# Group-norm mean removal folded into the value tokens of the RWKV branch, with constant setup, solver right-hand sides and waits rearranged

A Trainium2 kernel in raw Bass, reviewed for correctness before it was run.

## The reference

~~~python
import math
import jax, jax.numpy as jnp
from jax import lax
import numpy as np
D_MODEL = 1024
BATCH = 1
SEQ = 256
DEPTH = 1
MIX_WIDTH = D_MODEL
HEAD_DIM = 64
RWKV_WIDTH = MIX_WIDTH // 2
RWKV_HEADS = RWKV_WIDTH // HEAD_DIM
MOBA_WIDTH = MIX_WIDTH - RWKV_WIDTH
MOBA_HEADS = MOBA_WIDTH // HEAD_DIM
DECAY_LORA = 64
ICLR_LORA = 64
GATE_LORA = 128
DECAY_SCALE = math.exp(-0.5)
GN_EPS = 64e-5
MOBA_BLOCK = 256
MOBA_TOPK = 3
MOBA_Q_CHUNK = 32
MEM_LEN = 256
XATTN_HEADS = 4
XATTN_HEAD_DIM = D_MODEL // XATTN_HEADS
D_FF = 4 * D_MODEL
NORM_EPS = 1e-6
RWKV_IN = 3 * RWKV_WIDTH + DECAY_LORA + ICLR_LORA + GATE_LORA
MOBA_IN = 3 * MOBA_WIDTH
IN_WIDTH = RWKV_IN + MOBA_IN
kernel_name = "hymba_rwkv7_moba_xattn_sqrelu"
def rms_norm(x, g):
    xf = x.astype(jnp.float32)
    y = xf * lax.rsqrt(jnp.mean(xf * xf, axis=-1, keepdims=True) + NORM_EPS)
    return y * g.astype(jnp.float32)
def rwkv7_time_mix(z, mu, w0, w_up, a0, a_up, g_up, k_k, k_a, r_k, ln_w, ln_b):
    z = z.astype(jnp.float32)
    B, T, _ = z.shape
    H, N = RWKV_HEADS, HEAD_DIM
    z_prev = jnp.pad(z, ((0, 0), (1, 0), (0, 0)))[:, :-1]
    z = z + (z_prev - z) * mu
    r, k, v, wd, ad, gd = jnp.split(
        z, [RWKV_WIDTH, 2 * RWKV_WIDTH, 3 * RWKV_WIDTH,
            3 * RWKV_WIDTH + DECAY_LORA, 3 * RWKV_WIDTH + DECAY_LORA + ICLR_LORA], axis=-1)
    decay = jnp.exp(-DECAY_SCALE * jax.nn.sigmoid(w0 + jnp.tanh(wd) @ w_up))
    a = jax.nn.sigmoid(a0 + ad @ a_up)
    g = jax.nn.sigmoid(gd) @ g_up
    kk = k * k_k
    k = k * (1.0 + (a - 1.0) * k_a)
    hd = lambda t: t.reshape(B, T, H, N)
    r, k, v, decay, a, kk = hd(r), hd(k), hd(v), hd(decay), hd(a), hd(kk)
    kk = kk / jnp.maximum(jnp.sqrt(jnp.sum(kk * kk, axis=-1, keepdims=True)), 1e-12)
    def step(S, inp):
        r_t, w_t, k_t, v_t, kk_t, a_t = inp
        sa = jnp.einsum('bhvk,bhk->bhv', S, -kk_t)
        S = (S * w_t[:, :, None, :] + sa[..., None] * (kk_t * a_t)[:, :, None, :]
             + v_t[..., None] * k_t[:, :, None, :])
        y = jnp.einsum('bhvk,bhk->bhv', S, r_t)
        return S, y
    tm = lambda t: jnp.swapaxes(t, 0, 1)
    S0 = jnp.zeros((B, H, N, N), jnp.float32)
    _, ys = lax.scan(step, S0, (tm(r), tm(decay), tm(k), tm(v), tm(kk), tm(a)))
    y = tm(ys)
    m = jnp.mean(y, axis=-1, keepdims=True)
    var = jnp.mean((y - m) ** 2, axis=-1, keepdims=True)
    y = ((y - m) * lax.rsqrt(var + GN_EPS)).reshape(B, T, RWKV_WIDTH) * ln_w + ln_b
    bonus = jnp.sum(r * k * r_k, axis=-1, keepdims=True) * v
    return (y + bonus.reshape(B, T, RWKV_WIDTH)) * g
def moba_attention(q, k, v):
    B, T, _ = q.shape
    H, D, BLK, QC = MOBA_HEADS, HEAD_DIM, MOBA_BLOCK, MOBA_Q_CHUNK
    Tp = ((T + BLK - 1) // BLK) * BLK
    nb = Tp // BLK
    nc = Tp // QC
    pad = lambda t: jnp.pad(t, ((0, 0), (0, Tp - T), (0, 0))).reshape(B, Tp, H, D).transpose(0, 2, 1, 3)
    q, k, v = pad(q), pad(k), pad(v)
    kb = k.reshape(B, H, nb, BLK, D)
    vb = v.reshape(B, H, nb, BLK, D)
    kmean = jnp.mean(kb.astype(jnp.float32), axis=3)
    gate = jnp.einsum('bhtd,bhnd->bhtn', q.astype(jnp.float32), kmean)
    own = jnp.arange(Tp) // BLK
    past = jnp.arange(nb)[None, :] < own[:, None]
    gate = jnp.where(past, gate, -jnp.inf)
    n_sel = min(MOBA_TOPK, nb)
    _, idx = lax.top_k(gate, n_sel)
    valid = idx < own[None, None, :, None]
    scale = HEAD_DIM ** -0.5
    chunk = lambda t: jnp.moveaxis(t.reshape(B, H, nc, QC, *t.shape[3:]), 2, 0)
    gather = jax.vmap(jax.vmap(lambda t, i: t[i]))
    def attend(args):
        c, q_c, idx_c, val_c = args
        q0 = c * QC
        ob = q0 // BLK
        k_own = lax.dynamic_index_in_dim(kb, ob, axis=2, keepdims=False)
        v_own = lax.dynamic_index_in_dim(vb, ob, axis=2, keepdims=False)
        k_sel = gather(kb, idx_c)
        v_sel = gather(vb, idx_c)
        s_sel = jnp.einsum('bhqd,bhqnkd->bhqnk', q_c, k_sel).astype(jnp.float32) * scale
        s_sel = jnp.where(val_c[..., None], s_sel, -jnp.inf).reshape(B, H, QC, n_sel * BLK)
        s_own = jnp.einsum('bhqd,bhkd->bhqk', q_c, k_own).astype(jnp.float32) * scale
        qpos = q0 + jnp.arange(QC)
        kpos = ob * BLK + jnp.arange(BLK)
        s_own = jnp.where(kpos[None, :] <= qpos[:, None], s_own, -jnp.inf)
        p = jax.nn.softmax(jnp.concatenate([s_sel, s_own], axis=-1), axis=-1)
        p_sel = p[..., :n_sel * BLK].reshape(B, H, QC, n_sel, BLK)
        p_own = p[..., n_sel * BLK:]
        return (jnp.einsum('bhqnk,bhqnkd->bhqd', p_sel, v_sel.astype(jnp.float32))
                + jnp.einsum('bhqk,bhkd->bhqd', p_own, v_own.astype(jnp.float32)))
    outs = lax.map(attend, (jnp.arange(nc), chunk(q), chunk(idx), chunk(valid)))
    out = jnp.moveaxis(outs, 0, 2).reshape(B, H, Tp, D)[:, :, :T]
    return out.transpose(0, 2, 1, 3).reshape(B, T, MOBA_WIDTH)
def memory_cross_attention(u, m, w_q, w_kv, w_o):
    B, T, _ = u.shape
    q = (u @ w_q).reshape(B, T, XATTN_HEADS, XATTN_HEAD_DIM)
    k, v = jnp.split(m @ w_kv, 2, axis=-1)
    k = k.reshape(B, MEM_LEN, XATTN_HEADS, XATTN_HEAD_DIM)
    v = v.reshape(B, MEM_LEN, XATTN_HEADS, XATTN_HEAD_DIM)
    s = jnp.einsum('bthd,bmhd->bhtm', q, k).astype(jnp.float32) * (XATTN_HEAD_DIM ** -0.5)
    p = jax.nn.softmax(s, axis=-1)
    o = jnp.einsum('bhtm,bmhd->bthd', p, v.astype(jnp.float32)).reshape(B, T, D_MODEL)
    return o @ w_o
def setup_inputs(seed: int = 0) -> dict:
    key = jax.random.key(seed)
    ks = jax.random.split(key, 26)
    L = DEPTH
    f32 = jnp.float32
    nrm = lambda k, shape, s: jax.random.normal(k, shape, f32) * s
    return {
        "x": nrm(ks[0], (BATCH, SEQ, D_MODEL), 1.0),
        "mem": nrm(ks[1], (BATCH, MEM_LEN, D_MODEL), 1.0),
        "norm_mix": 1.0 + nrm(ks[2], (L, D_MODEL), 0.02),
        "w_in": nrm(ks[3], (L, D_MODEL, IN_WIDTH), D_MODEL ** -0.5),
        "rwkv_mu": jax.random.uniform(ks[4], (L, RWKV_IN), f32),
        "rwkv_w0": jax.random.uniform(ks[5], (L, RWKV_WIDTH), f32, -3.0, 1.0),
        "rwkv_w_up": nrm(ks[6], (L, DECAY_LORA, RWKV_WIDTH), 0.1 * DECAY_LORA ** -0.5),
        "rwkv_a0": nrm(ks[7], (L, RWKV_WIDTH), 0.1),
        "rwkv_a_up": nrm(ks[8], (L, ICLR_LORA, RWKV_WIDTH), 0.1 * ICLR_LORA ** -0.5),
        "rwkv_g_up": nrm(ks[9], (L, GATE_LORA, RWKV_WIDTH), GATE_LORA ** -0.5),
        "rwkv_k_k": 0.85 + nrm(ks[10], (L, RWKV_WIDTH), 0.02),
        "rwkv_k_a": 1.0 + nrm(ks[11], (L, RWKV_WIDTH), 0.02),
        "rwkv_r_k": nrm(ks[12], (L, RWKV_HEADS, HEAD_DIM), 0.1),
        "rwkv_ln_w": 1.0 + nrm(ks[13], (L, RWKV_WIDTH), 0.02),
        "rwkv_ln_b": nrm(ks[14], (L, RWKV_WIDTH), 0.01),
        "w_mix_out": nrm(ks[15], (L, MIX_WIDTH, D_MODEL), MIX_WIDTH ** -0.5),
        "norm_xattn": 1.0 + nrm(ks[16], (L, D_MODEL), 0.02),
        "norm_mem": 1.0 + nrm(ks[17], (L, D_MODEL), 0.02),
        "w_xq": nrm(ks[18], (L, D_MODEL, D_MODEL), D_MODEL ** -0.5),
        "w_xkv": nrm(ks[19], (L, D_MODEL, 2 * D_MODEL), D_MODEL ** -0.5),
        "w_xo": nrm(ks[20], (L, D_MODEL, D_MODEL), D_MODEL ** -0.5),
        "norm_ffn": 1.0 + nrm(ks[21], (L, D_MODEL), 0.02),
        "w_ff1": nrm(ks[22], (L, D_MODEL, D_FF), D_MODEL ** -0.5),
        "w_ff2": nrm(ks[23], (L, D_FF, D_MODEL), D_FF ** -0.5),
        "norm_final": 1.0 + nrm(ks[24], (D_MODEL,), 0.02),
    }
def reference(x, mem, norm_mix, w_in, rwkv_mu, rwkv_w0, rwkv_w_up, rwkv_a0, rwkv_a_up,
              rwkv_g_up, rwkv_k_k, rwkv_k_a, rwkv_r_k, rwkv_ln_w, rwkv_ln_b, w_mix_out,
              norm_xattn, norm_mem, w_xq, w_xkv, w_xo, norm_ffn, w_ff1, w_ff2, norm_final):
    h = x.astype(jnp.float32)
    for l in range(DEPTH):
        u = rms_norm(h, norm_mix[l])
        z = u @ w_in[l]
        y_rwkv = rwkv7_time_mix(z[..., :RWKV_IN], rwkv_mu[l], rwkv_w0[l], rwkv_w_up[l],
                                rwkv_a0[l], rwkv_a_up[l], rwkv_g_up[l], rwkv_k_k[l],
                                rwkv_k_a[l], rwkv_r_k[l], rwkv_ln_w[l], rwkv_ln_b[l])
        q, k, v = jnp.split(z[..., RWKV_IN:], 3, axis=-1)
        y_moba = moba_attention(q, k, v)
        h = h + jnp.concatenate([y_rwkv, y_moba], axis=-1) @ w_mix_out[l]
        h = h + memory_cross_attention(rms_norm(h, norm_xattn[l]), rms_norm(mem, norm_mem[l]),
                                       w_xq[l], w_xkv[l], w_xo[l])
        a = jnp.square(jax.nn.relu(rms_norm(h, norm_ffn[l]) @ w_ff1[l]))
        h = h + a @ w_ff2[l]
    return rms_norm(h, norm_final).astype(x.dtype)
_drawn_inputs = setup_inputs
def setup_inputs(seed=0):
    import zlib
    import numpy as np
    out = dict(_drawn_inputs(seed))
    spreads = {}
    factors = {'norm_mix': 3.729,
     'rwkv_w_up': 8.0,
     'rwkv_a0': 3.055,
     'rwkv_a_up': 3.557,
     'rwkv_k_k': 200.0,
     'rwkv_k_a': 6.699,
     'rwkv_ln_w': 49.143,
     'rwkv_ln_b': 172.425,
     'norm_xattn': 8.0,
     'norm_mem': 8.0,
     'norm_ffn': 16.98,
     'norm_final': 23.547}
    for name, (base, spread) in spreads.items():
        noise = np.random.default_rng([zlib.crc32(name.encode()), seed]).standard_normal(out[name].shape)
        drawn = base * np.exp(spread * noise) if base else spread * noise
        out[name] = __import__('jax').numpy.asarray(drawn.astype(out[name].dtype))
    for name, factor in factors.items():
        out[name] = (out[name] * factor).astype(out[name].dtype)
    return out
~~~

## The kernel before

This version passed the check below.

Parts that the change does not touch are left out, as marked.

~~~python
import math
from contextlib import ExitStack
import concourse.bass as bass
from concourse import mybir
D, T, M = 1024, 256, 256
KT = D // 128
RW, NH, HD = 512, 8, 64
NP = RW // 128
CH, BLK = 32, 16
NCH = T // CH
NG, NU = 4, 16
DECAY = math.exp(-0.5)
GN_EPS, NORM_EPS = 64e-5, 1e-6
XH, XD = 4, 256
NF = 8
NT = T // 128
NRAW, NSPLIT = 3, 3
NEG = -1e30
PARAMS = [("norm_mix", 8), ("norm_mem", 8), ("norm_xattn", 8), ("norm_ffn", 8), ("norm_final", 8),
          ("rwkv_mu", 14), ("rwkv_w0", 4), ("rwkv_a0", 4), ("rwkv_k_k", 4), ("rwkv_k_a", 4),
          ("rwkv_r_k", 4), ("rwkv_ln_w", 4), ("rwkv_ln_b", 4)]
ROW = {}
for _n, _c in PARAMS:
    ROW[_n] = sum(c for _, c in ROW.values()), _c
NROW = sum(c for _, c in PARAMS)
# ... lines 26 to 43 left out
UNITS = units()
# ... lines 45 to 47 left out
OUTS = []
# ... lines 49 to 51 left out
OUT_OF_HALF = {_s: _o for _o, _x in enumerate(OUTS) for _s in range(_x[1], _x[2] + 1)}
FIRST = {_x[3]: _o for _o, _x in reversed(list(enumerate(OUTS)))}
KIND = {_x[3]: [_o for _o, _y in enumerate(OUTS) if _y[3] == _x[3]] for _x in OUTS}
LAST = {_x[3]: _o for _o, _x in enumerate(OUTS)}
QUARTERS = []
# ... lines 57 to 73 left out
BEGUN, DONE = {}, {}
# ... lines 75 to 77 left out
ENDS = {DONE[_x[2]]: _o for _o, _x in enumerate(OUTS)}
AFTER = {_q + 1: _o for _q, _o in ENDS.items()}
def nth(o):
    return sum(x[3] == OUTS[o][3] for x in OUTS[:o])
def build(nc, io, out):
    f32, f32r = mybir.dt.float32, mybir.dt.float32r
    ALU, ACT, AX = mybir.AluOpType, mybir.ActivationFunctionType, mybir.AxisListType
    ctx = ExitStack()
    with ctx:
        def sb(name, shape, dt=f32):
            return ctx.enter_context(nc.sbuf_tensor(name, shape, dt))
        def sem(name):
            return ctx.enter_context(nc.semaphore(name))
# ... lines 91 to 110 left out
        small = sb("small", [128, 16])
        s0 = sb("s0", [128, NP, T])
        s1 = sb("s1", [128, NP, T])
        s2 = sb("s2", [128, NP, T])
        s3 = sb("s3", [128, NP, T])
        s4 = sb("s4", [128, NP, T])
        AR = sb("AR", [128, NP, NT, 2, 128])
        btok = sb("btok", [128, NT, RW])
        U = sb("U", [128, 2 * NH, 128])
        X = sb("X", [128, 4, 512])
        neu = sb("neu", [128, 5, 4, 128])
        pend = sb("pend", [128, NP, NCH])
        par = sb("par", [128, NROW])
        onemu = sb("onemu", [128, 14])
        ident = sb("ident", [128, 128])
        ones = sb("ones", [128, 128])
        hblock = sb("hblock", [128, 128])
        masks = sb("masks", [128, 5, CH])
        causal = sb("causal", [128, 384])
        ind = sb("ind", [128, 32])
        sel = sb("sel", [128, 128])
        side = sb("side", [128, 2])
        eye = sb("eye", [128, HD])
        eps = sb("eps", [128, 2])
        row_sum = sb("row_sum", [128, 4])
        one_k_a = sb("one_k_a", [128, NP])
        ktok, vtok = by_token(zT[:, 4:8, :]), by_token(zT[:, 0:4, :])
        prow = prob[:, 0, 0:128]
        stage = [xval, by_token(xkey[:, :, :])]
        reset = flat(X[:, :, :])[:, 0:NP * T]
        whole = flat(X[:, :, :])[:, 1024:1024 + 5 * 128].rearrange("p (m c) -> p m c", m=5)
        halves = flat(neu[:, 4, :, :])[:, 0:5 * 2 * CH].rearrange("p (m a t) -> p m a t", m=5, a=2)
        PHI = flat(X[:, :, :])[:, 0:6 * 256].rearrange("p (c h k) -> p c h k", c=6, h=NP)
        powers = [flat(neu[:, i, :, :]).rearrange("p (u t) -> p u t", u=NU) for i in range(5)]
# ... lines 145 to 162 left out
        bank = [ctx.enter_context(nc.psum_tensor(f"bank{i}", [128, 512], f32)) for i in range(8)]
# ... lines 164 to 179 left out
        act_hidden, dve_hidden, act_part, dve_add, dve_square = sem("act_hidden"), sem("dve_hidden"), sem("act_part"), sem("dve_add"), sem("dve_square")
        dve_shift, act_gates, pe_lora, act_lora = sem("dve_shift"), sem("act_gates"), sem("pe_lora"), sem("act_lora")
        dve_sums, act_exp = sem("dve_sums"), sem("act_exp")
        act_kk, pe_kk, dve_kk, act_kkroot, dve_kkinv = sem("act_kk"), sem("pe_kk"), sem("dve_kk"), sem("act_kkroot"), sem("dve_kkinv")
        pe_spread, dve_kk_all, dve_A, dve_B = sem("pe_spread"), sem("dve_kk_all"), sem("dve_A"), sem("dve_B")
        dve_keys, dve_reads = sem("dve_keys"), sem("dve_reads")
        pe_bonus, dve_bonus = sem("pe_bonus"), sem("dve_bonus")
        pe_btok, act_btok, dve_ktok, pe_vtok, act_vtok = sem("pe_btok"), sem("act_btok"), sem("dve_ktok"), sem("pe_vtok"), sem("act_vtok")
        pe_mats, dve_mats, dve_side, dve_blocks = sem("pe_mats"), sem("dve_mats"), sem("dve_side"), sem("dve_blocks")
        pe_join, act_join, dve_inverse = sem("pe_join"), sem("act_join"), sem("dve_inverse")
        pe_right, act_right = sem("pe_right"), sem("act_right")
        pe_solve, act_solve, dve_solve = sem("pe_solve"), sem("act_solve"), sem("dve_solve")
        pe_outq, act_out, dve_q = sem("pe_outq"), sem("act_out"), sem("dve_q")
        pe_phi, dve_decay, dve_phi, act_source = sem("pe_phi"), sem("dve_decay"), sem("dve_phi"), sem("act_source")
        pe_psi, pe_state, dve_state = sem("pe_psi"), sem("pe_state"), sem("dve_state")
        pe_states_out, dve_states_out = sem("pe_states_out"), sem("dve_states_out")
        pe_mean, dve_center, act_dev = sem("pe_mean"), sem("dve_center"), sem("act_dev")
        pe_var, act_std, dve_std = sem("pe_var"), sem("act_std"), sem("dve_std")
        pe_norm, dve_norm, pe_gate, act_gate, dve_gate = (
            sem(n) for n in ("pe_norm", "dve_norm", "pe_gate", "act_gate", "dve_gate"))
        pe_scores, dve_scores, act_prob, dve_prob = sem("pe_scores"), sem("dve_scores"), sem("act_prob"), sem("dve_prob")
        pe_pair, dve_pair, act_pair, dve_weigh = sem("pe_pair"), sem("dve_pair"), sem("act_pair"), sem("dve_weigh")
        pe_flip, act_flip, pe_mix_v, act_mix_v, dve_mix_v = (
            sem(n) for n in ("pe_flip", "act_flip", "pe_mix_v", "act_mix_v", "dve_mix_v"))
        pe_turn, act_turn, pe_values, act_values, dve_values = (
            sem(n) for n in ("pe_turn", "act_turn", "pe_values", "act_values", "dve_values"))
        dve_ln_b, gain_in, pe_resid, act_resid = sem("dve_ln_b"), sem("gain_in"), sem("pe_resid"), sem("act_resid")
        pe_acc, dve_h, act_hsum, dve_hsum, act_hroot = (
            sem(n) for n in ("pe_acc", "dve_h", "act_hsum", "dve_hsum", "act_hroot"))
        dve_hgain, dve_hinv, act_final, dve_final = sem("dve_hgain"), sem("dve_hinv"), sem("act_final"), sem("dve_final")
        def gain(name, k):
            return par[:, ROW[name][0] + k:ROW[name][0] + k + 1]
        def pair(x):
            return x.rearrange("p (a t) -> p a t", a=2)
        def quad(x):
# ... lines 215 to 219 left out
        def rows(h):
            return slice(HD * (h % 2), HD * (h % 2) + HD)
        def cols(h):
            return slice(HD * h, HD * h + HD)
        def unit_of(g, j):
            return g // 2, 4 * (g % 2) + j
        def tokens_of(n):
            return slice(128 * n, 128 * n + 128)
        def source(c):
# ... lines 229 to 250 left out
        def _(sp):
# ... lines 252 to 255 left out
            for half in range(2):
                c, k = slice(512 * half, 512 * half + 512), slice(4 * half, 4 * half + 4)
                sp.dma_start(stage[0][:, :, c], x[:, :, c]).then_inc(x_in[half], 16)
                sp.dma_start(first_to[:, k, :], first[:, k, UNITS[0][3]:UNITS[0][3] + 256]).then_inc(first_in[half], 16)
            def load_unit(u):
                what, src, r, c, _ = UNITS[u]
# ... lines 262 to 290 left out
            sp.wait_ge(out_done, 64)
        @block.gpsimd
        def _(pool):
            n = [0]
# ... lines 295 to 297 left out
                pool.wait_ge(pool_link, n[0])
            def select(ap, pattern, base, cm, op=ALU.is_ge, fill=0.0):
                link(nc.gpsimd.affine_select(out=ap, in_=ap, compare_op=op, fill=fill, base=base,
                                             pattern=pattern, channel_multiplier=cm))
            link(nc.gpsimd.memset(ident[:, :], 0.0))
            select(ident[:, :], [[-1, 128]], 0, 1, ALU.not_equal, 1.0)
            nc.gpsimd.memset(eps[:, 0:1], NORM_EPS)
            nc.gpsimd.memset(ones[:, :], 1.0 / D).then_inc(pool_const, 1)
            for t, v in ((hblock, 1.0 / HD), (ind, 0.0), (sel, 0.0), (causal, 0.0)):
                nc.gpsimd.memset(t[:], v)
            nc.gpsimd.memset(reset, 1.0)
            nc.gpsimd.memset(whole[:, :, :], 1.0)
            link(nc.gpsimd.memset(eps[:, 1:2], GN_EPS))
            nc.gpsimd.memset(ind[:, 0:2], 1.0)
            link(nc.gpsimd.memset(reset.rearrange("p (c t) -> p c t", t=CH)[:, :, 0:1], 0.0))
            hb = hblock[:, :].rearrange("p (b k) -> p b k", b=2)
            select(hb, [[-HD, 2], [0, HD]], 0, 1)
            select(hb, [[HD, 2], [0, HD]], HD - 1, -1)
            select(ind[:, 0:2], [[-HD, 2]], 0, 1)
            select(ind[:, 0:2], [[HD, 2]], HD - 1, -1)
            for p in range(NP):
                select(sel[32 * p:32 * p + 32, :].rearrange("p (e k) -> p e k", e=2), [[-1, 2], [0, HD]], 0, 1,
                       ALU.not_equal, 1.0)
            for part in range(4):
                m = whole[:, part, :]
                select(m, [[1, 128]], 0 if part % 2 else -1, -1)
                select(m.rearrange("p (c r) -> p c r", r=CH), [[-CH, 128 // CH], [0, CH]], 0, 1)
            m = whole[:, 4, :]
            select(m, [[1, 128]], -1, -1)
            mb = m.rearrange("p (c r) -> p c r", r=BLK)
            select(mb, [[-BLK, 128 // BLK], [0, BLK]], 0, 1)
            select(mb, [[BLK, 128 // BLK], [0, BLK]], BLK - 1, -1)
            link(nc.gpsimd.tensor_tensor(whole[:, 0, :], whole[:, 0, :], whole[:, 4, :], ALU.subtract))
            link(nc.gpsimd.tensor_tensor(halves.rearrange("p m a t -> p m (a t)"), whole[:, :, 0:2 * CH],
                                         whole[:, :, 2 * CH:4 * CH], ALU.add))
            link(nc.gpsimd.tensor_tensor(masks[:, :, :], halves[:, :, 0, :], halves[:, :, 1, :], ALU.add))
            nc.gpsimd.affine_select(out=causal[:, 0:128], in_=causal[:, 0:128], compare_op=ALU.is_ge, fill=NEG, base=0,
                                    pattern=[[-1, 128]], channel_multiplier=1)
            nc.gpsimd.affine_select(out=causal[:, 128:384], in_=causal[:, 128:384], compare_op=ALU.is_ge, fill=NEG, base=128,
                                    pattern=[[-1, 256]], channel_multiplier=1).then_inc(pool_const, 1)
            pool.wait_ge(dve_q, 4)
            pool.dma_start(gate_up, io["rwkv_g_up"].rearrange("l r c -> (l r) c")).then_inc(gate_in, 16)
# ... lines 340 to 356 left out
        def _(pe):
            mm, turn_op = nc.tensor.matmul, nc.tensor.transpose
            pe.wait_ge(pool_const, 1)
            at = [0]
            def quarter(q):
# ... lines 362 to 490 left out
            def params(part):
                if part == 0:
                    pe.wait_ge(mix_in, 16)
                    turn_op(B[5][:, 0:8], prow[0:8, :], ident[0:8, 0:8]).then_inc(pe_params, 1)
                else:
                    pe.wait_ge(params_in, 16 * (len(PARAMS) - 1))
                    pe.wait_ge(dve_params, 1)
                    turn_op(B[5][:, 0:NROW], prow[0:NROW, :], ident[0:NROW, 0:NROW]).then_inc(pe_params, 1)
            def load(m, q):
                if m == 0:
# ... lines 501 to 551 left out
            def spread_heads(signal):
# ... lines 553 to 555 left out
                last.then_inc(signal, 1)
            def by_pair(banks, lhs, rhs, signal):
                for p in range(NP):
                    last = mm(B[banks[p // 2]][:, (p % 2) * T:(p % 2) * T + T], lhs(p), rhs(p), start=True, stop=True)
                last.then_inc(signal, 1)
            def key_sums():
                pe.wait_ge(pool_const, 2)
                pe.wait_ge(act_kk, 1)
                pe.wait_ge(act_lora, 1)
# ... lines 565 to 567 left out
                    return
                pe.wait_ge(dve_kkinv, 1)
                spread_heads(pe_spread)
            def tokens():
                pe.wait_ge(dve_tails, 1)
                pe.wait_ge(dve_kk_all, 1)
                for src, b in ((s0, 0), (s1, 2)):
                    for n in range(NT):
                        for p in range(NP):
                            last = turn_op(B[b + n][:, tokens_of(p)], src[:, p, tokens_of(n)], ident[:, :])
                last.then_inc(pe_btok, 1)
            def vtokens():
                pe.wait_ge(dve_shift, 7)
                pe.wait_ge(act_btok, 1)
                pe.wait_ge(dve_ktok, 1)
                for n in range(NT):
                    for p in range(NP):
                        last = turn_op(B[1 + n][:, tokens_of(p)], zT[:, 8 + p, tokens_of(n)], ident[:, :])
                last.then_inc(pe_vtok, 1)
            def bonus():
                pe.wait_ge(act_btok, 1)
                pe.wait_ge(dve_ktok, 1)
                pe.wait_ge(dve_reads, 1)
                by_pair((3, 0), lambda p: hblock[:, :], lambda p: s2[:, p, :], pe_bonus)
            def chunk(c):
                return slice(CH * c, CH * c + CH)
            def mats(n, p):
                if n == 0 and p == 0:
                    pe.wait_ge(act_vtok, 1)
                    pe.wait_ge(dve_bonus, 1)
                for i, src in enumerate((s3, s4)):
                    for c, e in ((c, e) for c in range(4) for e in range(2)):
                        r, o = slice(HD * e, HD * e + HD), 128 * p + 64 * i
                        dst = B[2 * n + e][chunk(c), o:o + 64].rearrange("p (a t) -> p a t", a=2)
                        last = mm(dst, src[r, p, 128 * n + CH * c:128 * n + CH * c + CH], AR[r, p, n, :, chunk(c)],
                                  start=True, stop=True)
                if p == NP - 1:
                    last.then_inc(pe_mats, 1)
            def join(step, part):
# ... lines 607 to 609 left out
                else:
                    pe.wait_ge(act_right, 2)
                    pe.wait_ge(dve_blocks, 2)
                    pe.wait_ge(act_join, 1)
                for u in range(NH * part, NH * part + NH):
                    n, h = divmod(u, NH)
                    corner = X[:, 2 * n + h % 2, 128 * (h // 2):128 * (h // 2) + CH]
                    for c in range(4):
                        lhs, rhs = (corner, powers[3][:, u, :]) if step == 0 else (powers[2][:, u, :], powers[4][:, u, :])
                        last = mm(B[step][chunk(c), CH * u:CH * u + CH], lhs[chunk(c)], rhs[chunk(c)], start=True, stop=True)
                if part == 1:
                    last.then_inc(pe_join, 1)
            def right(g):
                pe.wait_ge(dve_mats, 1 + g // 2)
                n, first = g // 2, 4 * (g % 2)
                w = B[g][:, :].rearrange("p (j x k) -> p j x k", j=4, x=2)
                for j in range(4):
                    h = first + j
                    o = 128 * (h // 2) + 2 * CH
                    for c in range(4):
                        mm(w[chunk(c), j, 0, :], X[chunk(c), 2 * n + h % 2, o:o + CH], vtok[chunk(c), n, cols(h)],
                           start=True, stop=True)
                for j in (0, 2):
                    last = turn_op(w[:, j:j + 2, 1, :], AR[:, (first + j) // 2, n, 0, :], ident[:, :])
                last.then_inc(pe_right, 1)
            def by_chunk(b, lhs, rhs):
                for j in range(4):
                    for c in range(4):
                        last = mm(B[b][chunk(c), tokens_of(j)], lhs(j)[chunk(c)], rhs(j)[chunk(c)], start=True, stop=True)
                return last
            def solve(g):
                pe.wait_ge(dve_inverse, 1)
                pe.wait_ge(act_right, NG)
                by_chunk(g, lambda j: powers[4][:, 4 * g + j, :], lambda j: U[:, 4 * g + j, :]).then_inc(pe_solve, 1)
            def outq(n, p):
                if n == 0 and p == 0:
                    pe.wait_ge(act_solve, 2)
# ... lines 647 to 649 left out
                for c, e in tiles:
                    k = 128 * p + 3 * CH
                    mm(B[c][rows(e), o:o + CH], vtok[chunk(c), n, cols(2 * p + e)], X[chunk(c), 2 * n + e, k:k + CH],
                       start=True, stop=False)
                for half in range(2):
                    for c, e in tiles:
# ... lines 656 to 689 left out
            def state(c):
                if c == 1:
                    pe.wait_ge(act_source, 2)
                else:
                    pe.wait_ge(dve_state, c - 1)
                for h in range(NH):
                    o = 64 * (h // 2)
                    last = mm(B[c % 2][rows(h), o:o + 64], PHI[rows(h), c - 1, h // 2, :], states(c - 1)[rows(h), o:o + 64],
                              start=True, stop=True)
                last.then_inc(pe_state, 1)
            def states_out():
                pe.wait_ge(dve_state, NCH - 2)
                for p in range(NP):
                    for c, h in ((c, h) for c in range(1, NCH) for h in (2 * p, 2 * p + 1)):
                        o = T * ((h // 2) % 2) + CH * c
                        last = mm(B[h // 4][rows(h), o:o + CH], states(c - 1)[rows(h), 64 * (h // 2):64 * (h // 2) + 64],
                                  s1[rows(h), h // 2, CH * c:CH * c + CH], start=True, stop=True)
                last.then_inc(pe_states_out, 1)
            def center():
                pe.wait_ge(dve_states_out, 1)
                by_pair((2, 3), lambda p: hblock[:, :], lambda p: s0[:, p, :], pe_mean)
            def deviation():
                pe.wait_ge(act_dev, 1)
                head_sums(s1, pe_var)
            def normalize():
                pe.wait_ge(dve_std, 1)
                spread_heads(pe_norm)
            def gate():
                pe.wait_ge(gate_in, 16)
                pe.wait_ge(dve_norm, 1)
                by_pair((0, 3), lambda p: gate_up[:, tokens_of(p)], lambda p: zT[:, 13, :], pe_gate)
            def pair_scores(i):
                if i == 0:
# ... lines 723 to 809 left out
            dense(2)
            mats(0, 0)
            mats(0, 1)
            dense(1)
            mats(0, 2)
            mats(0, 3)
            dense(3)
            mats(1, 0)
            mats(1, 1)
            mats(1, 2)
            mats(1, 3)
            right(0)
            right(1)
            load(1, 2)
            dense(4)
            load(1, 3)
            right(2)
            right(3)
            dense(1)
            join(0, 0)
            join(0, 1)
            dense(2)
            join(1, 0)
            dense(3)
            pair_scores(0)
            join(1, 1)
            dense(1)
            solve(0)
            solve(1)
            solve(2)
# ... lines 840 to 877 left out
            pair_values(2)
            dense(1)
            state(3)
            dense(1)
            state(4)
            dense(1)
            state(5)
            dense(1)
            state(6)
            dense(1)
            states_out()
            dense(1)
            center()
            pair_scores(3)
            dense(2)
            deviation()
            dense(2)
            pair_flip(3)
            normalize()
            dense(3)
            pair_values(3)
            gate()
            dense(19)
            rms(2)
            dense(7)
# ... lines 903 to 931 left out
        def _(act):
            op = nc.scalar.activation
            act.wait_ge(pool_const, 1)
            op(small[:, 15:16], eps[:, 0:1], ACT.Sqrt)
            links = [0]
# ... lines 937 to 977 left out
            def hidden(o):
                n = nth(o)
                act.wait_ge(dve_square, n + 1)
                k = 4 * (n // 2 % 2) + 2 * (n % 2)
                op(op_hi[1][:, k:k + 2, :], pair(hid_sq[:, n % 2, :]), ACT.Copy).then_inc(act_hidden, 1)
            def load(m, q):
                n = 4 * m + q
# ... lines 985 to 1017 left out
            def gates():
                act.wait_ge(dve_shift, 1)
                op(zT[:, 13, :], zT[:, 13, :], ACT.Sigmoid)
                op(zT[0:64, 12, :], zT[0:64, 12, :], ACT.Tanh).then_inc(act_gates, 1)
            def rates():
                act.wait_ge(pe_lora, 1)
# ... lines 1024 to 1033 left out
            def key_sums():
                act.wait_ge(dve_shift, 3)
                for p in range(NP):
                    last = op(s4[:, p, :], zT[:, 4 + p, :], ACT.Square, scale=gain("rwkv_k_k", p))
# ... lines 1038 to 1050 left out
            def vtokens():
                act.wait_ge(pe_vtok, 1)
                act.wait_ge(dve_reads, 1)
                op(vtok[:, 0, :], B[1][:, :], ACT.Copy)
                op(vtok[:, 1, :], B[2][:, :], ACT.Copy).then_inc(act_vtok, 1)
            def right(g):
                act.wait_ge(pe_right, g + 1)
                op(U[:, 4 * g:4 * g + 4, :], quad(B[g][:, :]), ACT.Copy).then_inc(act_right, 1)
            def join():
# ... lines 1060 to 1065 left out
            def outq(part):
                act.wait_ge(pe_outq, 2)
                for c in ((0, 1), (2, 3))[part]:
                    if c >= 2:
                        act.wait_ge(dve_q, c - 1)
                    op(s0[:, :, :].rearrange("p a (n c t) -> p n a c t", n=NT, c=4)[:, :, :, c, :], by_side(B[c][:, 0:256]),
                       ACT.Copy).then_inc(act_out, 1)
            def source_out(b):
                act.wait_ge(pe_psi, 1)
                n = 512 if b < 3 else 256
                op(sources[b][:, 0:n], B[b][:, 0:n], ACT.Copy).then_inc(act_source, 1)
            def deviation():
                act.wait_ge(dve_center, 1)
                op(s1[:, :, :], s0[:, :, :], ACT.Square).then_inc(act_dev, 1)
            def deviation_root():
                act.wait_ge(pe_var, 1)
                op(hsum[:, :], B[0][:, 0:T], ACT.Sqrt, scale=1.0 / HD, bias=eps[:, 1:2]).then_inc(act_std, 1)
            def gate(b):
                act.wait_ge(dve_gate, b + 1)
                op(op_hi[0][:, 2 * b:2 * b + 2, :], s0[:, 2 * b:2 * b + 2, :], ACT.Copy).then_inc(act_gate, 1)
            def pair_scores(i):
                act.wait_ge(dve_pair, i + 1)
                for e, n in ((e, n) for e in range(2) for n in range(NT)):
                    p = prob[:, e, 128 * n:128 * n + 128 * (n + 1)]
                    last = op(p, p, ACT.Exp, bias=small[:, 2 * n + e:2 * n + e + 1],
# ... lines 1091 to 1110 left out
            def values(h):
                act.wait_ge(pe_values, h + 1)
                op(op_hi[1][:, 2 * h:2 * h + 2, :], pair(B[4][:, :]), ACT.Copy).then_inc(act_values, 1)
            def residual(i):
                n, j = divmod(i, 2)
# ... lines 1116 to 1394 left out
        def _(dve):
            tt, ts, stt, cp = (nc.vector.tensor_tensor, nc.vector.tensor_scalar,
                               nc.vector.scalar_tensor_tensor, nc.vector.tensor_copy)
            dve.wait_ge(pool_const, 1)
            links = [0]
            def link(ins):
# ... lines 1401 to 1403 left out
            def lo(s):
                dve.wait_ge(hi_done, s + 1)
                r, view = split_views(s)
                tt(view(w_lo), r, view(w_hi).bitcast(f32), ALU.subtract).then_inc(lo_done, 1)
            def follow(o):
                what, j = OUTS[o][3:5]
# ... lines 1410 to 1413 left out
            def take(o):
# ... lines 1415 to 1436 left out
                if what == "z" and n:
                    dve.wait_ge(dve_shift, n)
                if what in ("mv", "xv"):
                    values_of, m = (mval, 0) if what == "mv" else (xval, 1)
# ... lines 1441 to 1458 left out
            def shift(n, j):
                dve.wait_ge(act_rest, n + 1)
                for a in range(2):
                    t = 2 * j + a
                    last = stt(out=zT[:, t, 1:T], in0=tmp[:, 0, a * T:a * T + T - 1], scalar=gain("rwkv_mu", t),
                               in1=zT[:, t, 1:T], op0=ALU.mult, op1=ALU.add)
                last.then_inc(dve_shift, 1)
            def operand(what, j):
                dve.wait_ge(act_op, op_no(what, j) + 1)
# ... lines 1468 to 1478 left out
            def square(n):
# ... lines 1480 to 1482 left out
                x = tmp[:, n % 2, :]
                stt(out=hid_sq[:, n % 2, :], in0=x, scalar=0.0, in1=x, op0=ALU.max, op1=ALU.mult).then_inc(dve_square, 1)
            def hidden(n):
                dve.wait_ge(act_hidden, n + 1)
                k = 4 * (n // 2 % 2) + 2 * (n % 2)
                tt(op_lo[1][:, k:k + 2, :], pair(hid_sq[:, n % 2, :]), op_hi[1][:, k:k + 2, :].bitcast(f32),
                   ALU.subtract).then_inc(dve_hidden, 1)
            def params(part):
                dve.wait_ge(pe_params, part + 1)
# ... lines 1492 to 1512 left out
            def copies(half):
                for q in (2 * half, 2 * half + 1):
                    dve.wait_ge(act_op, q + 1)
                    cp(hT[:, 2 * q:2 * q + 2, :], pair(B[q][:, :])).then_inc(dve_copy, 1)
            def diagonal_of(m):
                dve.wait_ge(act_root, m + 1)
# ... lines 1519 to 1534 left out
            def sums():
                dve.wait_ge(act_lora, 1)
                dve.wait_ge(pool_const, 2)
                link(nc.vector.tensor_tensor_scan(out=flat(s1[:, :, :]), data0=reset, data1=flat(s0[:, :, :]),
                                                  initial=0.0, op0=ALU.mult, op1=ALU.add))
                tt(s0[:, :, :], s1[:, :, :], s0[:, :, :], ALU.subtract).then_inc(dve_sums, 1)
            def invert(signal):
                nc.vector.reciprocal(hsum[:, :], hsum[:, :]).then_inc(signal, 1)
# ... lines 1543 to 1548 left out
            def keys(step):
# ... lines 1550 to 1557 left out
                if step == 1:
# ... lines 1559 to 1561 left out
                    stt(out=AR[:, :, :, 0, :].rearrange("p a n t -> p (a n) t"), in0=q(s4), scalar=-1.0,
                        in1=q(s0), op0=ALU.mult, op1=ALU.mult).then_inc(dve_A, 1)
                if step == 2:
                    dve.wait_ge(act_factor, 1)
# ... lines 1566 to 1571 left out
            def reads(step):
                if step == 0:
                    dve.wait_ge(dve_shift, 5)
                    q = lambda x: x.rearrange("p a (n t) -> p (a n) t", n=NT)
                    tt(AR[:, :, :, 1, :].rearrange("p a n t -> p (a n) t"), q(zT[:, 0:4, :]), q(s2[:, :, :]), ALU.mult)\
                        .then_inc(dve_R, 1)
                if step == 1:
                    dve.wait_ge(dve_keys, 1)
                    at_end = pend[:, :, :].rearrange("p a c -> p (a c)").unsqueeze(2).to_broadcast([128, NP * NCH, CH])
                    chunks = lambda x: x[:, :, :].rearrange("p a (c t) -> p (a c) t", t=CH)
                    tt(chunks(s0), chunks(s3), at_end, ALU.mult)
                    tt(chunks(s1), chunks(s4), at_end, ALU.mult).then_inc(dve_tails, 1)
                if step == 2:
                    dve.wait_ge(dve_R, 1)
                    for p in range(NP):
                        last = stt(out=s2[:, p, :], in0=zT[:, p, :], scalar=gain("rwkv_r_k", p), in1=zT[:, 4 + p, :],
                                   op0=ALU.mult, op1=ALU.mult)
                    last.then_inc(dve_reads, 1)
            def bonus():
                dve.wait_ge(pe_bonus, 1)
                for a, b in ((0, 3), (2, 0)):
                    last = stt(out=s2[:, a:a + 2, :], in0=pair(B[b][:, :]), scalar=float(HD), in1=zT[:, 8 + a:10 + a, :],
                               op0=ALU.mult, op1=ALU.mult)
                last.then_inc(dve_bonus, 1)
            def tokens():
                dve.wait_ge(pe_btok, 1)
                dve.wait_ge(dve_reads, 1)
                cp(ktok[:, 0, :], B[2][:, :])
                cp(ktok[:, 1, :], B[3][:, :]).then_inc(dve_ktok, 1)
            def mats(n):
                of_bank = powers[0].rearrange("p (n a e) t -> p n e a t", n=NT, e=2)
                dve.wait_ge(pe_mats, n + 1)
                for e in range(2):
# ... lines 1605 to 1607 left out
                    last = tt(of_bank[:, n, e, :, :], b[:, :, 0, :],
                              masks[:, 4, :].unsqueeze(1).to_broadcast([128, NP, CH]), ALU.mult)
                last.then_inc(dve_mats, 1)
            def sides():
                dve.wait_ge(pool_const, 2)
                for b in range(2):
                    last = nc.vector.reduce_sum(
# ... lines 1615 to 1617 left out
            def blocks():
                dve.wait_ge(dve_mats, 2)
                dve.wait_ge(dve_side, 1)
                squares = lambda x: x.rearrange("p u (b t) -> p t b u", b=2)
# ... lines 1622 to 1671 left out
                              ALU.add)
                last.then_inc(dve_phi, 1)
            def state(c):
                dve.wait_ge(act_source, c % 4 + 1)
                dve.wait_ge(pe_state, c)
                tt(states(c), B[c % 2][:, 0:256], source(c), ALU.add).then_inc(dve_state, 1)
            def states_out():
                dve.wait_ge(pe_states_out, 1)
                for b in range(2):
                    y = s0[:, 2 * b:2 * b + 2, CH:T]
                    last = tt(y, pair(B[b][:, :])[:, :, CH:T], y, ALU.add)
                last.then_inc(dve_states_out, 1)
            def center():
                dve.wait_ge(dve_states_out, 1)
                dve.wait_ge(pe_mean, 1)
                for b in range(2):
                    y = s0[:, 2 * b:2 * b + 2, :]
                    last = stt(out=y, in0=pair(B[2 + b][:, :]), scalar=-1.0, in1=y, op0=ALU.mult, op1=ALU.add)
                last.then_inc(dve_center, 1)
            def deviation():
                dve.wait_ge(act_std, 1)
                invert(dve_std)
            def normalize():
                dve.wait_ge(pe_norm, 1)
                dve.wait_ge(dve_ln_b, NP)
                for p in range(NP):
                    last = stt(out=s0[:, p, :], in0=B[p][:, 0:T],
                               scalar=gain("rwkv_ln_w", p), in1=s0[:, p, :], op0=ALU.mult, op1=ALU.mult)
                link(last)
                tt(s0[:, :, :], s0[:, :, :], s2[:, :, :], ALU.add).then_inc(dve_norm, 1)
            def gate(b):
                dve.wait_ge(dve_norm, 1)
                dve.wait_ge(pe_gate, 1)
                y = s0[:, 2 * b:2 * b + 2, :]
                tt(y, pair(B[(0, 3)[b]][:, :]), y, ALU.mult).then_inc(dve_gate, 1)
            def gate_lo(b):
                dve.wait_ge(act_gate, b + 1)
                tt(op_lo[0][:, 2 * b:2 * b + 2, :], s0[:, 2 * b:2 * b + 2, :],
                   op_hi[0][:, 2 * b:2 * b + 2, :].bitcast(f32), ALU.subtract).then_inc(dve_gate, 1)
            def pair_scores(i):
                dve.wait_ge(pe_pair, i + 1)
# ... lines 1713 to 1728 left out
            def pair_values(i):
                dve.wait_ge(act_mix_v, i + 1)
                tt(op_lo[0][:, 4 + i, :], B[5][:, 0:T], op_hi[0][:, 4 + i, :].bitcast(f32), ALU.subtract).then_inc(dve_mix_v, 1)
            def scores(h):
                dve.wait_ge(pe_scores, h + 1)
                if h:
                    dve.wait_ge(pe_turn, h)
                link(ts(xprob, pair(B[4][:, :]), XD ** -0.5, None, ALU.mult))
                nc.vector.reduce_max(small[:, 0:2], xprob, AX.X, negate=True).then_inc(dve_scores, 1)
            def weigh(h):
                dve.wait_ge(act_prob, h + 1)
# ... lines 1740 to 1879 left out
            state(2)
            take(16)
            state(3)
            lo(35)
            lo(36)
            state(4)
            state(5)
            state(6)
            lo(37)
            states_out()
            pair_values(2)
            lo(38)
            center()
            pair_scores(3)
            take(17)
            pair_weigh(3)
            deviation()
            lo(39)
            take(18)
            normalize()
            lo(40)
            lo(41)
            take(19)
            pair_values(3)
            lo(42)
# ... lines 1905 to 2095 left out
INPUTS = ["x", "mem", "norm_mix", "w_in", "rwkv_mu", "rwkv_w0", "rwkv_w_up", "rwkv_a0", "rwkv_a_up", "rwkv_g_up",
          "rwkv_k_k", "rwkv_k_a", "rwkv_r_k", "rwkv_ln_w", "rwkv_ln_b", "w_mix_out", "norm_xattn", "norm_mem",
          "w_xq", "w_xkv", "w_xo", "norm_ffn", "w_ff1", "w_ff2", "norm_final"]
def kernel(**inputs):
# ... lines 2100 to 2104 left out
    for name in INPUTS:
        a = np.ascontiguousarray(inputs[name])
        arrays[f"in_{name}"] = a
        io[name] = nc.dram_tensor(f"in_{name}", a.shape, mybir.dt.from_np(a.dtype), kind="ExternalInput").ap()
    out = nc.dram_tensor("out", (1, T, D), mybir.dt.float32, kind="ExternalOutput").ap()
# ... lines 2110 to 2112 left out
~~~

## The change

The RWKV output is linear in v along the value axis. Multiplying each value-token tile by `less_mean` = identity minus the per-head averaging block therefore makes every later output already centred. The change builds that matrix on GpSimd and replaces the value transposes by matmuls against it. It deletes the `center` stage on TensorE and VectorE together with its two semaphores. The right-hand-side matmuls are also issued per token half rather than per group, and the constant setup is regrouped.

~~~diff
--- before.py
+++ after.py
@@ -128,8 +128,9 @@
         masks = sb("masks", [128, 5, CH])
         causal = sb("causal", [128, 384])
         ind = sb("ind", [128, 32])
         sel = sb("sel", [128, 128])
+        less_mean = sb("less_mean", [128, 128])
         side = sb("side", [128, 2])
         eye = sb("eye", [128, HD])
         eps = sb("eps", [128, 2])
         row_sum = sb("row_sum", [128, 4])
@@ -192,9 +193,9 @@
         pe_outq, act_out, dve_q = sem("pe_outq"), sem("act_out"), sem("dve_q")
         pe_phi, dve_decay, dve_phi, act_source = sem("pe_phi"), sem("dve_decay"), sem("dve_phi"), sem("act_source")
         pe_psi, pe_state, dve_state = sem("pe_psi"), sem("pe_state"), sem("dve_state")
         pe_states_out, dve_states_out = sem("pe_states_out"), sem("dve_states_out")
-        pe_mean, dve_center, act_dev = sem("pe_mean"), sem("dve_center"), sem("act_dev")
+        act_dev = sem("act_dev")
         pe_var, act_std, dve_std = sem("pe_var"), sem("act_std"), sem("dve_std")
         pe_norm, dve_norm, pe_gate, act_gate, dve_gate = (
             sem(n) for n in ("pe_norm", "dve_norm", "pe_gate", "act_gate", "dve_gate"))
         pe_scores, dve_scores, act_prob, dve_prob = sem("pe_scores"), sem("dve_scores"), sem("act_prob"), sem("dve_prob")
@@ -306,14 +307,15 @@
             for t, v in ((hblock, 1.0 / HD), (ind, 0.0), (sel, 0.0), (causal, 0.0)):
                 nc.gpsimd.memset(t[:], v)
             nc.gpsimd.memset(reset, 1.0)
             nc.gpsimd.memset(whole[:, :, :], 1.0)
+            nc.gpsimd.memset(ind[:, 0:2], 1.0)
             link(nc.gpsimd.memset(eps[:, 1:2], GN_EPS))
-            nc.gpsimd.memset(ind[:, 0:2], 1.0)
             link(nc.gpsimd.memset(reset.rearrange("p (c t) -> p c t", t=CH)[:, :, 0:1], 0.0))
             hb = hblock[:, :].rearrange("p (b k) -> p b k", b=2)
             select(hb, [[-HD, 2], [0, HD]], 0, 1)
             select(hb, [[HD, 2], [0, HD]], HD - 1, -1)
+            link(nc.gpsimd.tensor_tensor(less_mean[:, :], ident[:, :], hblock[:, :], ALU.subtract))
             select(ind[:, 0:2], [[-HD, 2]], 0, 1)
             select(ind[:, 0:2], [[HD, 2]], HD - 1, -1)
             for p in range(NP):
                 select(sel[32 * p:32 * p + 32, :].rearrange("p (e k) -> p e k", e=2), [[-1, 2], [0, HD]], 0, 1,
@@ -576,14 +578,15 @@
                         for p in range(NP):
                             last = turn_op(B[b + n][:, tokens_of(p)], src[:, p, tokens_of(n)], ident[:, :])
                 last.then_inc(pe_btok, 1)
             def vtokens():
+                pe.wait_ge(pool_const, 2)
                 pe.wait_ge(dve_shift, 7)
                 pe.wait_ge(act_btok, 1)
                 pe.wait_ge(dve_ktok, 1)
                 for n in range(NT):
                     for p in range(NP):
-                        last = turn_op(B[1 + n][:, tokens_of(p)], zT[:, 8 + p, tokens_of(n)], ident[:, :])
+                        last = mm(B[1 + n][:, tokens_of(p)], zT[:, 8 + p, tokens_of(n)], less_mean[:, :], start=True, stop=True)
                 last.then_inc(pe_vtok, 1)
             def bonus():
                 pe.wait_ge(act_btok, 1)
                 pe.wait_ge(dve_ktok, 1)
@@ -618,21 +621,22 @@
                         lhs, rhs = (corner, powers[3][:, u, :]) if step == 0 else (powers[2][:, u, :], powers[4][:, u, :])
                         last = mm(B[step][chunk(c), CH * u:CH * u + CH], lhs[chunk(c)], rhs[chunk(c)], start=True, stop=True)
                 if part == 1:
                     last.then_inc(pe_join, 1)
-            def right(g):
-                pe.wait_ge(dve_mats, 1 + g // 2)
-                n, first = g // 2, 4 * (g % 2)
-                w = B[g][:, :].rearrange("p (j x k) -> p j x k", j=4, x=2)
-                for j in range(4):
-                    h = first + j
+            def right_side(g):
+                return B[g][:, :].rearrange("p (j x k) -> p j x k", j=4, x=2)
+            def right(n):
+                pe.wait_ge(dve_mats, 1 + n)
+                for h in range(NH):
+                    w = right_side(2 * n + h // 4)
                     o = 128 * (h // 2) + 2 * CH
                     for c in range(4):
-                        mm(w[chunk(c), j, 0, :], X[chunk(c), 2 * n + h % 2, o:o + CH], vtok[chunk(c), n, cols(h)],
+                        mm(w[chunk(c), h % 4, 0, :], X[chunk(c), 2 * n + h % 2, o:o + CH], vtok[chunk(c), n, cols(h)],
                            start=True, stop=True)
-                for j in (0, 2):
-                    last = turn_op(w[:, j:j + 2, 1, :], AR[:, (first + j) // 2, n, 0, :], ident[:, :])
-                last.then_inc(pe_right, 1)
+                for g in (2 * n, 2 * n + 1):
+                    for j in (0, 2):
+                        last = turn_op(right_side(g)[:, j:j + 2, 1, :], AR[:, (4 * (g % 2) + j) // 2, n, 0, :], ident[:, :])
+                    last.then_inc(pe_right, 1)
             def by_chunk(b, lhs, rhs):
                 for j in range(4):
                     for c in range(4):
                         last = mm(B[b][chunk(c), tokens_of(j)], lhs(j)[chunk(c)], rhs(j)[chunk(c)], start=True, stop=True)
@@ -704,11 +708,8 @@
                         o = T * ((h // 2) % 2) + CH * c
                         last = mm(B[h // 4][rows(h), o:o + CH], states(c - 1)[rows(h), 64 * (h // 2):64 * (h // 2) + 64],
                                   s1[rows(h), h // 2, CH * c:CH * c + CH], start=True, stop=True)
                 last.then_inc(pe_states_out, 1)
-            def center():
-                pe.wait_ge(dve_states_out, 1)
-                by_pair((2, 3), lambda p: hblock[:, :], lambda p: s0[:, p, :], pe_mean)
             def deviation():
                 pe.wait_ge(act_dev, 1)
                 head_sums(s1, pe_var)
             def normalize():
@@ -818,14 +819,12 @@
             mats(1, 1)
             mats(1, 2)
             mats(1, 3)
             right(0)
-            right(1)
             load(1, 2)
             dense(4)
             load(1, 3)
-            right(2)
-            right(3)
+            right(1)
             dense(1)
             join(0, 0)
             join(0, 1)
             dense(2)
@@ -886,9 +885,8 @@
             state(6)
             dense(1)
             states_out()
             dense(1)
-            center()
             pair_scores(3)
             dense(2)
             deviation()
             dense(2)
@@ -1074,9 +1072,9 @@
                 act.wait_ge(pe_psi, 1)
                 n = 512 if b < 3 else 256
                 op(sources[b][:, 0:n], B[b][:, 0:n], ACT.Copy).then_inc(act_source, 1)
             def deviation():
-                act.wait_ge(dve_center, 1)
+                act.wait_ge(dve_states_out, 1)
                 op(s1[:, :, :], s0[:, :, :], ACT.Square).then_inc(act_dev, 1)
             def deviation_root():
                 act.wait_ge(pe_var, 1)
                 op(hsum[:, :], B[0][:, 0:T], ACT.Sqrt, scale=1.0 / HD, bias=eps[:, 1:2]).then_inc(act_std, 1)
@@ -1588,8 +1586,9 @@
                                    op0=ALU.mult, op1=ALU.mult)
                     last.then_inc(dve_reads, 1)
             def bonus():
                 dve.wait_ge(pe_bonus, 1)
+                dve.wait_ge(dve_shift, 7)
                 for a, b in ((0, 3), (2, 0)):
                     last = stt(out=s2[:, a:a + 2, :], in0=pair(B[b][:, :]), scalar=float(HD), in1=zT[:, 8 + a:10 + a, :],
                                op0=ALU.mult, op1=ALU.mult)
                 last.then_inc(dve_bonus, 1)
@@ -1680,15 +1679,8 @@
                 for b in range(2):
                     y = s0[:, 2 * b:2 * b + 2, CH:T]
                     last = tt(y, pair(B[b][:, :])[:, :, CH:T], y, ALU.add)
                 last.then_inc(dve_states_out, 1)
-            def center():
-                dve.wait_ge(dve_states_out, 1)
-                dve.wait_ge(pe_mean, 1)
-                for b in range(2):
-                    y = s0[:, 2 * b:2 * b + 2, :]
-                    last = stt(out=y, in0=pair(B[2 + b][:, :]), scalar=-1.0, in1=y, op0=ALU.mult, op1=ALU.add)
-                last.then_inc(dve_center, 1)
             def deviation():
                 dve.wait_ge(act_std, 1)
                 invert(dve_std)
             def normalize():
@@ -1888,9 +1880,8 @@
             lo(37)
             states_out()
             pair_values(2)
             lo(38)
-            center()
             pair_scores(3)
             take(17)
             pair_weigh(3)
             deviation()
~~~

## The check

The check is the build for the chip, then a run in the instruction-level simulator with its race detector on. The run must end, and the outputs must be finite and agree with the reference within bounds. The ways it can end:

A. it passes
B. a data race: two accesses to the same memory (SBUF, PSUM or DRAM) that nothing orders, a PSUM bank conflict among them
C. a semaphore race: a wait that different increments can meet, or an increment or clear that is not ordered with a wait and can change what the wait sees
D. deadlock or hang: instructions wait on each other for ever, whether the build finds the cycle, the simulator stops, or the run times out
E. NaN or inf turns up in an output or on the way
F. wrong values: finite, but they differ from the reference by more than the check allows
G. a read of memory that was never written or still holds another tile's data, or an access out of bounds
H. the build refuses the kernel: no space, an operand or instruction that the hardware rules do not allow, or a check of the builder such as low-precision accumulation
I. the chip stops the program with an error

## The review, before the run

**Algebra.** `mm(..., zT[:, 8 + p, ...], less_mean, ...)` gives z·(I − H), with tokens on partitions. H is block diagonal with 1/64, so the entries 63/64 and −1/64 are exact in fp32. State, solve and output all carry v linearly, and the A half of `U` does not use `vtok`, so the head mean of y vanishes up to rounding. The bonus still reads uncentred v from `zT[:, 8 + a:10 + a, :]`; `vtok` lives in `zT[:, 0:4]`. Values look right.

**`less_mean`.** It is built after the two linked `hb` selects and long after `ident`, and it is linked itself. It precedes the second `pool_const` increment, and PE now waits `pool_const, 2`. GpSimd reaches that increment without waiting on another engine. The tile costs 512 bytes per partition. Safe unless SBUF was already full.

**`right(n)`.** It writes B[2n] and B[2n+1], whose last readers are covered by `dve_mats, 1 + n`. Increments of `pe_right` are two per call, four in all, in order g = 0..3. ACT waits `g + 1`, and all matmuls into B[g] precede that increment on PE. Safe.

**Removed `center`.**
- ACT's Square now waits `dve_states_out`. That follows `pe_states_out`, so overwriting `s1` is ordered after PE's reads.
- Columns 0:CH of `s0` come from ACT's own `outq`. VectorE's `states_out` touches the other columns and already had to be ordered behind those ACT writes, so the chain through it should cover them; the exact wait is in omitted lines.
- `head_sums` reuses B[0] after `act_dev`, which follows VectorE's read of B[0].
- `normalize` writes B[0..3] after `dve_std`. VectorE had already waited `act_source` ≥ 4 in `state(3)`, so ACT's reads of B[2] and B[3] are ordered.

**New wait in `bonus`.** `dve_shift, 7` is the total from seven shifts, and v belongs to the last two of them. The shifts must already precede `bonus` on VectorE, so no self-wait hang appears.

**GpSimd setup: least trust.** Before, the order was `memset(ind, 0.0)` in the loop, `link(memset(eps[:, 1:2]))`, then `memset(ind[:, 0:2], 1.0)`. The link waits on `pool_link`, so the zero fill had completed before the ones were written.

Now `nc.gpsimd.memset(ind[:, 0:2], 1.0)` stands before that link. Between the two writes there are only memsets of `sel`, `causal`, `reset` and `whole`, with no increment and no wait. Both write `ind[:, 0:2]` on all 128 partitions, 8 bytes per partition. The later link orders the ones against the `select` calls but not against the zero fill.

The Trainium skill's "GPSIMD Engine Reference" says consecutive Pool instructions are no barrier and that completion only gates what waits on the semaphore. Its measured case is a read across cores. Here each core writes its own partitions twice, so silicon and the simulated values may well come out right. What matters is whether the detector accepts program order alone.

The surrounding code suggests it does not. The first link exists only for write-after-write: `reset` 1.0 then 0.0 in column 0, and formerly `ind`. VectorE guards even same-engine write-after-read: `dve.wait_ge(dve_R, 1)` before rewriting `s2`, and `dve.wait_ge(dve_reads, 1)` before rewriting `ktok`'s memory. Among the lines shown, no other GpSimd or VectorE overlap goes without a wait.

If it is reported, it is an unordered pair of writes to SBUF at the start of the run, ahead of any output comparison. The repair is to put the line back after the `eps` link.

**Residual doubt.** The detector may treat same-engine writes as ordered, in which case nothing else found would fail.

Chances: A 22%, B 67%, C 2%, D 2%, E 1%, F 2%, G 1%, H 3%, I 0%.

Forecast: B.

## The result

The version failed with a data race.

~~~text
RaceCondition: Single-core race (core 0)
WRITE(ind) without proper synchronization with prior op WRITE(ind) which is Pool instruction #11, but this WRITE is only synchronized with Pool instructions through #7.
Prior Instruction I-282 :  PL Memset out=[dt.float32@ind_set:[[32, 128], [1, 32]]] mode=Const constant=0 
Current Instruction I-287 :  PL Memset out=[dt.float32@ind_set:[[32, 128], [1, 2]]] mode=Const constant=1065353216 
~~~

## The repair

A later version passed the same check. Against the failing version:

~~~diff
--- before.py
+++ after.py
@@ -302,20 +302,20 @@
                                              pattern=pattern, channel_multiplier=cm))
             link(nc.gpsimd.memset(ident[:, :], 0.0))
             select(ident[:, :], [[-1, 128]], 0, 1, ALU.not_equal, 1.0)
             nc.gpsimd.memset(eps[:, 0:1], NORM_EPS)
             nc.gpsimd.memset(ones[:, :], 1.0 / D).then_inc(pool_const, 1)
             for t, v in ((hblock, 1.0 / HD), (ind, 0.0), (sel, 0.0), (causal, 0.0)):
                 nc.gpsimd.memset(t[:], v)
             nc.gpsimd.memset(reset, 1.0)
             nc.gpsimd.memset(whole[:, :, :], 1.0)
+            link(nc.gpsimd.memset(eps[:, 1:2], GN_EPS))
             nc.gpsimd.memset(ind[:, 0:2], 1.0)
-            link(nc.gpsimd.memset(eps[:, 1:2], GN_EPS))
             link(nc.gpsimd.memset(reset.rearrange("p (c t) -> p c t", t=CH)[:, :, 0:1], 0.0))
             hb = hblock[:, :].rearrange("p (b k) -> p b k", b=2)
             select(hb, [[-HD, 2], [0, HD]], 0, 1)
             select(hb, [[HD, 2], [0, HD]], HD - 1, -1)
             link(nc.gpsimd.tensor_tensor(less_mean[:, :], ident[:, :], hblock[:, :], ALU.subtract))
             select(ind[:, 0:2], [[-HD, 2]], 0, 1)
             select(ind[:, 0:2], [[HD, 2]], HD - 1, -1)
             for p in range(NP):
                 select(sel[32 * p:32 * p + 32, :].rearrange("p (e k) -> p e k", e=2), [[-1, 2], [0, HD]], 0, 1,
~~~

## Why

**The fault.** `ind` is filled in two steps on GpSimd. The loop over `((hblock, 1.0 / HD), (ind, 0.0), (sel, 0.0), (causal, 0.0))` clears all 32 columns. Then `nc.gpsimd.memset(ind[:, 0:2], 1.0)` overwrites the first two columns on the same 128 partitions. The second write needs a wait that covers the first.

In the version that passed, that wait came from `link(nc.gpsimd.memset(eps[:, 1:2], GN_EPS))`, which stood between the two. The part of `link` that is printed ends in `pool.wait_ge(pool_link, n[0])`. The link has nothing to do with `ind` as data, but it made GpSimd wait for a memset issued after the zero fill. The change moved the write of ones above this line, so no wait was left between the two writes.

**The message.** From the zero fill of `ind` on, the issue order is: `ind` zeros, `sel`, `causal`, `reset`, `whole`, `ind[:, 0:2]` ones. That is six memsets, and I-282 to I-287 are six numbers. The two access patterns agree: `[1, 32]` with constant 0, then `[1, 2]` with constant 1065353216, which is the bit pattern of fp32 1.0.

The message puts the zero fill at Pool instruction #11 and says the second write is synchronised only through #7. Counting back from #11 gives `hblock` #10, `ones` #9 and the memset of `eps[:, 0:1]` #8. So #7 is the last instruction before that memset, at the linked `select` on `ident` (the select or its wait; the numbering does not say which). That was the last wait before the pair. The `.then_inc(pool_const, 1)` on `ones` is an increment, and GpSimd does not wait on it here.

The link that now follows the ones comes too late. It orders both writes before the later `select` calls on `ind`, but not the ones after the zeros.

**The repair.** One line changes place: the linked `eps[:, 1:2]` memset goes back above `memset(ind[:, 0:2], 1.0)`. When its wait returns, the checker counts every earlier Pool instruction as done, #11 among them. The next link, on the `reset` column, then covers the ones before the selects read them. This supplies the missing ordering itself and does not hide the race, and it costs no extra wait. It restores the order of the earlier passing version.

Everything else in the change is the same in the version that passed: `less_mean`, the matmuls in `vtokens`, the regrouped `right`, the removal of `center`, and the new waits on `pool_const` and `dve_shift`. None of it has anything to do with this failure, and the repaired version also passed the comparison with the reference.

**Not settled.** The run stopped at the race, so nothing shows whether `ind` would have held wrong values. Linking the zero fill of `ind` alone would also order the pair, at the price of one more wait (not run).

## On a chip

Nothing shown settles that it would do harm on a chip. The Trainium skill's "GPSIMD Engine Reference" says nothing synchronises the Q7 cores between consecutive Pool instructions beyond what an instruction's own implementation does, but the stale bytes it measured come from reading partitions that another core wrote. Here each core writes its own partitions twice with four memsets between, so the wrong order looks unlikely, though the page does not promise that it cannot happen.

## The review in hindsight

The review was right in letter, place and mechanism. The deciding step was to list what stood between the two writes of `ind` before and after the move: "Between the two writes there are only memsets of `sel`, `causal`, `reset` and `whole`, with no increment and no wait." It also saw that the later link orders the ones against the selects and not against the zero fill.

The open question was whether program order on one engine is enough for the detector. The review answered it from the kernel itself: existing links and self-waits such as `dve.wait_ge(dve_R, 1)` guard overlaps inside a single engine. The tool's wording, "only synchronized with Pool instructions through #7", confirms that reading. The repair it named, putting the line back after the `eps` link, is the one that passed. No real flaw stands out.

## What to carry to other kernels

When a line moves past a call that waits, list every earlier write that the wait covered, including writes to buffers the call does not name. Here a linked memset of `eps` was the only thing ordering two writes of `ind`. The race detector does not take program order on GpSimd as ordering between two overlapping writes; it asks for a wait or an explicit drain between them that covers the first, and a wait placed after both does not help.
